# A change to a kernel

A Trainium2 kernel in raw Bass. Each change is traced through the code before it is run; then its result is given, and at the end why.

## The inputs

From the reference program:

~~~python
D_MODEL = 1024
BATCH = 1
SEQ = 256
DEPTH = 1
N_MIXERS = 2
MLSTM_HEADS = 4
MLSTM_DK = 128
MLSTM_DV = D_MODEL // MLSTM_HEADS
MLSTM_CHUNK = 128
QK_WIDTH = MLSTM_HEADS * MLSTM_DK
V_WIDTH = MLSTM_HEADS * MLSTM_DV
N_GATE_COLS = 4 * MLSTM_HEADS
MLSTM_IN_WIDTH = 2 * QK_WIDTH + 2 * V_WIDTH + N_GATE_COLS
FORGET_BIAS = 3.0
POOL_WINDOWS = (2, 4, 8, 16)
POOL_GROUPS = len(POOL_WINDOWS)
POOL_GROUP_WIDTH = D_MODEL // POOL_GROUPS
D_FF = 4 * D_MODEL
PLE_DIM = 256
N_MLSTM_LAYERS = (DEPTH + N_MIXERS - 1) // N_MIXERS
N_POOL_LAYERS = DEPTH // N_MIXERS
EPS = 1e-6
CHUNK = 64
Q_BLOCK = 128
FOX_HEADS = 8
FOX_HEAD_DIM = 64
FOX_WIDTH = FOX_HEADS * FOX_HEAD_DIM
RWKV_HEADS = 8
RWKV_HEAD_DIM = 64
RWKV_WIDTH = RWKV_HEADS * RWKV_HEAD_DIM
W_LORA = 64
A_LORA = 64
G_LORA = 128
GN_EPS = 64e-5
PEER_HEADS = 8
PEER_N_KEYS = 128
PEER_N_EXPERTS = PEER_N_KEYS * PEER_N_KEYS
PEER_HALF = 128
PEER_TOPK = 16
PEER_TOKEN_BLOCK = 128
DN_ALPHA = (2 * DEPTH) ** 0.25
LN_EPS = 1e-5
def setup_inputs(seed=0):
    out = dict(first_inputs(seed))
    for name, value in second_inputs(seed + 1).items():
        if name != "x":
            out[name + "_2"] = value
    return out
def setup_inputs(seed=0):
    import zlib
    import numpy as np
    out = dict(_drawn_inputs(seed))
    spreads = {}
    factors = {'norm_ple': 5.877,
     'ple_gate_b': 26.945,
     'fox_f_bias_2': 38.144,
     'rwkv_w2_2': 8.0,
     'rwkv_k_k_2': 37.732,
     'rwkv_k_a_2': 3.901,
     'rwkv_ln_g_2': 4.872,
     'rwkv_ln_b_2': 33.527,
     'ln1_b_2': 3.963,
     'ln2_b_2': 5.682}
    for name, (base, spread) in spreads.items():
        noise = np.random.default_rng([zlib.crc32(name.encode()), seed]).standard_normal(out[name].shape)
        drawn = base * np.exp(spread * noise) if base else spread * noise
        out[name] = __import__('jax').numpy.asarray(drawn.astype(out[name].dtype))
    for name, factor in factors.items():
        out[name] = (out[name] * factor).astype(out[name].dtype)
    return out
~~~

## The kernel

This version passes the check below. Parts that the changes do not touch are left out, as marked.

~~~python
from contextlib import ExitStack
import concourse.bass as bass
from concourse import mybir
ALU = mybir.AluOpType
ACT = mybir.ActivationFunctionType
F32 = mybir.dt.float32
F32R = mybir.dt.float32r
BF16 = mybir.dt.bfloat16
U32 = mybir.dt.uint32
AX_X = mybir.AxisListType.X
P = 128
S = 256
NT = S // P
# ... lines 14 to 20 left out
FH, FD = 8, 64
# ... lines 22 to 29 left out
PH, NK, TOPK = 8, 128, 16
LISTS = 2 * PH
COUNTS = [
    ("qk", 8), ("v", 8), ("o", 8), ("mix_out", 8), ("w1", 32), ("w2", 32), ("ple_gate", 8), ("ple", 2),
    ("rwkv", RW_CHUNKS), ("fox_qk", 8), ("fox_v", 4), ("gates", 16), ("p_fox", 4), ("p_rwkv", 4), ("w_o", 8),
    ("peer_q", 16), ("keys", 2), ("u", NK), ("v_table", NK),
]
FIRST = {}
_at = 0
for _name, _n in COUNTS:
    FIRST[_name] = _at
    _at += _n
N_ITEMS = _at
RING = 4
# ... lines 44 to 65 left out
def bass_blocks(nc, weights, x_in, p_in, vec_in, rows_in, gate_w_in, lora_in, mb_in, fb_in, out):
    with ExitStack() as ctx:
        base = 16512
        slab = ctx.enter_context(nc.sbuf_tensor("slab", [P, 53208], F32))
        def at(name, shape, dt, offset):
            return nc.alloc_sbuf_tensor_at(name, shape, dt, offset=base + offset)
        H = at("H", [P, NT, D], F32, 0)
        XH = at("XH", [P, KC, S], F32R, 8192)
        XL = at("XL", [P, KC, S], F32R, 16384)
        RAW = at("RAW", [P, RING, D], F32, 24576)
# ... lines 76 to 92 stand in the diff
        A0 = 81664
        M0 = A0 + 114688
        mask_m = at("mask_m", [P, 2, 2, S], F32, M0)
        fpt = at("fpt", [P, 2, 384], F32, M0)
# ... lines 97 to 102 left out
        sel8 = at("sel8", [FH, FH, P], F32, M0 + 10496)
# ... lines 104 to 130 left out
        YFH = at("YFH", [P, 4, S], F32R, A0 + 24576)
        YFL = at("YFL", [P, 4, S], F32R, A0 + 28672)
        YRH = at("YRH", [P, 4, S], F32R, A0 + 32768)
        YRL = at("YRL", [P, 4, S], F32R, A0 + 36864)
# ... lines 135 to 141 stand in the diff
        CR = at("CR", [P, NPAIR, NCH, 2, CH_T], F32, A0 + 49152)
        PK = at("PK", [P, NCH, 2, NPAIR, P], F32, A0 + 57344)
        BKT = at("BKT", [P, NCH, NPAIR, P], F32, A0 + 73728)
        UV = at("UV", [P, NCH, NPAIR, P], F32, A0 + 81920)
# ... lines 146 to 150 left out
        GL = at("GL", [P, NPAIR, NCH], F32, C0 + 7328)
# ... lines 152 to 163 left out
        HS = at("HS", [P, NK, S], F32, A0)
# ... lines 165 to 167 left out
        SC = at("SC", [P, NT, LISTS, NK], F32, R0 + 32768)
# ... lines 169 to 175 left out
        bp = at("bp", [P, PH, TOPK], U32, R0 + 3584)
        bai = at("bai", [P, PH, TOPK], U32, R0 + 4096)
        bbi = at("bbi", [P, PH, TOPK], U32, R0 + 4608)
# ... lines 179 to 189 stand in the diff
        LB2 = at("LB2", [P, D], F32, 20480)
        PS = ctx.enter_context(nc.psum_tensor("PS", [P, 8, 512], F32))
        sems = {}
        def sem(name):
            if name not in sems:
                sems[name] = ctx.enter_context(nc.semaphore(name))
            return sems[name]
        w_landed = [sem(f"w_landed{i}") for i in range(RING)]
        w_hi, w_lo, w_used = sem("w_hi"), sem("w_lo"), sem("w_used")
# ... lines 199 to 204 left out
        def after(name, n=1):
# ... lines 206 to 209 left out
        def _(sp):
            sp.dma_start(H[:, :, :], x_in.rearrange("(t p) d -> p t d", p=P)).then_inc(sem("x_landed"), 16)
            for n in range(RING):
                sp.dma_start(RAW[:, n, :], weights[n]).then_inc(w_landed[n], 16)
            full = (N_ITEMS // RING) * RING
            with sp.Fori(1, N_ITEMS // RING) as i:
                for slot in range(RING):
                    n = i * RING
                    sp.wait_ge(w_lo, n + (slot + 1 - RING))
                    sp.dma_start(RAW[:, slot, :], weights[bass.ds(n + slot, 1)].rearrange("a p d -> p (a d)")).then_inc(w_landed[slot], 16)
            for n in range(full, N_ITEMS):
                sp.wait_ge(w_lo, n + 1 - RING)
                sp.dma_start(RAW[:, n % RING, :], weights[n]).then_inc(w_landed[n % RING], 16)
# ... lines 223 to 227 left out
        def _(pool):
            made = sem("pool_made")
            count = [0]
            def link(ins):
                count[0] += 1
                ins.then_inc(made, 1)
                pool.wait_ge(made, count[0])
# ... lines 235 to 237 left out
            link(nc.gpsimd.memset(ident[:, :], 1.0))
            keep(ident[:, :], [[-1, P]], 0, 1, ALU.is_equal)
            nc.gpsimd.memset(ones_row[:, :], 1.0).then_inc(sem("ident_ready"), 1)
            link(nc.gpsimd.memset(sel4[:, :, :], 1.0))
            keep(sel4[:, :, :], [[-1, MH], [0, P]], 0, 1, ALU.is_equal)
            link(nc.gpsimd.memset(sel8[:, :, :], 1.0))
            keep(sel8[:, :, :], [[-1, FH], [0, P]], 0, 1, ALU.is_equal)
# ... lines 245 to 251 left out
            for half in range(2):
                v = mask_r[64 * half:64 * half + 64, :]
# ... lines 254 to 263 left out
            link(nc.gpsimd.iota(iota_f[:, :], [[1, P]], base=0, channel_multiplier=0,
# ... lines 265 to 270 left out
            full = (N_ITEMS // RING) * RING
# ... lines 272 to 277 left out
        def _(act):
            A = nc.scalar.activation
            feed_at = [0]
            def split_high(n, slot, used=None):
                act.wait_ge(w_landed[slot], landed_value(n))
                if used is not None:
                    act.wait_ge(w_used, used)
                nc.scalar.copy(WH[:, slot, :], RAW[:, slot, :]).then_inc(w_hi, 1)
# ... lines 286 to 292 left out
            def used(n):
                feed(n)
                act.wait_ge(w_used, n + 1)
# ... lines 296 to 302 left out
            def root(r, src, dst, msem):
                act.wait_ge(sem("ms_ready"), msem)
                A(dst, src, ACT.Sqrt).then_inc(sem("sq_ready"), 1)
            def sumsq(r, h_sem, h_val):
                act.wait_ge(sem(h_sem), h_val)
                for t in range(NT):
                    A(XS[:, t, :], H[:, t, :], ACT.Square, accum_out=ST[:, 2 * r + t:2 * r + t + 1]).then_inc(
                        sem("ss_ready"), 1)
            def evac_high(r, gain):
                for c in range(KC):
                    act.wait_ge(sem("tr_ready"), 4 * r + c // 2 + 1)
                    src = PS[:, 4 + c // 2, (c % 2) * S:(c % 2 + 1) * S]
                    A(XH[:, c, :], src, ACT.Copy, scale=col(gain, c) if gain else 1.0).then_inc(sem("xh_ready"), 1)
# ... lines 316 to 318 left out
            nc.scalar.copy(FWH[:, :, :], gw[:, :, 16:24]).then_inc(sem("gwh_ready"), 1)
# ... lines 320 to 325 left out
            A(GA[:, 2:4, :], f2, ACT.Abs).then_inc(sem("g_act"), 1)
            act.wait_ge(sem("g_act"), 1)
            A(GA[:, 2:4, :], GA[:, 2:4, :], ACT.Exp, scale=-1.0).then_inc(sem("g_act"), 1)
            act.wait_ge(sem("g_act"), 2)
            act.wait_ge(sem("consts_ready"), 1)
            A(GA[:, 2:4, :], GA[:, 2:4, :], ACT.Ln, bias=eps_c[0:MH, 0:1]).then_inc(sem("g_act"), 1)
            act.wait_ge(sem("m_ready"), 1)
            A(GA[:, 0:2, :], GA[:, 0:2, :], ACT.Exp, scale=-1.0).then_inc(sem("emt_ready"), 1)
# ... lines 334 to 338 left out
            for e in range(2 * MH):
                act.wait_ge(sem("w_ready"), e + 1)
                A(WE[:, e % 2], WE[:, e % 2], ACT.Exp, scale=-1.0).then_inc(sem("e_ready"), 1)
            act.wait_ge(sem("fin_done"), 2 * MH)
            for t in range(NT):
                for h in range(MH):
                    last = A(XS[:, t, h * MDV:(h + 1) * MDV], hacc[:, t, h * MDV:(h + 1) * MDV], ACT.Square,
                             accum_out=ST[:, 24 + 4 * t + h:25 + 4 * t + h])
# ... lines 347 to 353 left out
            def z_high(m):
                act.wait_ge(sem("zf_ready"), m + 1)
                nc.scalar.copy(ZH[:, m, :], ZF[:, m % 4, :]).then_inc(sem("zh_ready"), 1)
            for m in range(32):
# ... lines 358 to 360 left out
                A(RT[:, m % 4, :], PS[:, 4 + m % 4, 0:S], ACT.Relu).then_inc(sem("relu_ready"), 1)
# ... lines 362 to 369 left out
            nc.scalar.copy(PTH[:, :, :], PS[:, 0, :].rearrange("p (c s) -> p c s", c=2)).then_inc(sem("pth_ready"), 1)
# ... lines 371 to 380 left out
            for m in range(RW_CHUNKS):
# ... lines 382 to 384 left out
                nc.scalar.copy(Z[:, m, 1:S + 1], PS[:, 4 + m % 4, 0:S]).then_inc(sem("b2_out"), 1)
            for m in range(8):
                used(FIRST["fox_qk"] + m)
                nc.scalar.copy(fqk[:, m, :], PS[:, 4 + (RW_CHUNKS + m) % 4, 0:S]).then_inc(sem("b2_out"), 1)
# ... lines 389 to 391 left out
            A(LT[:, 1, :], SH[:, 13, :], ACT.Sigmoid).then_inc(sem("lt_ready"), 1)
            feed(FIRST["fox_v"] + 3)
            act.wait_ge(sem("fr_ready"), 1)
            A(fr[:, 1, :], fr[:, 0, :], ACT.Abs).then_inc(sem("f_act"), 1)
            act.wait_ge(sem("f_act"), 1)
            A(fr[:, 1, :], fr[:, 1, :], ACT.Exp, scale=-1.0).then_inc(sem("f_act"), 1)
            act.wait_ge(sem("f_act"), 2)
            A(fr[:, 1, :], fr[:, 1, :], ACT.Ln, bias=eps_c[0:FH, 0:1]).then_inc(sem("f_act"), 1)
# ... lines 400 to 407 left out
            nc.scalar.copy(GG[:, :, :].rearrange("p c s -> p (c s)"), PS[:, 0:2, :].rearrange("p b n -> p (b n)")).then_inc(
# ... lines 409 to 412 left out
            A(T[1][:, :, :], T[5][:, :, :], ACT.Exp, scale=DECAY)
            A(T[2][:, :, :], T[2][:, :, :], ACT.Exp, scale=-DECAY).then_inc(sem("gdec_ready"), 1)
            def gate_out(g):
                used(FIRST["gates"] + 4 * g + 3)
                for t in range(NT):
                    last = A(SG[:, t, g * 512:(g + 1) * 512], PS[:, 2 * ((g + 1) % 2) + t, :], ACT.Sigmoid)
# ... lines 419 to 424 left out
            def f_exp(h):
                act.wait_ge(sem("fmax_ready"), h + 1)
                s0 = 64 + 8 * (h % 2)
                A(fp[:, h % 2, 0:P], fp[:, h % 2, 0:P], ACT.Exp, bias=ST[:, s0 + 2:s0 + 3], scale=FD ** -0.5,
                  accum_out=ST[:, s0 + 4:s0 + 5])
                A(fp[:, h % 2, P:384], fp[:, h % 2, P:384], ACT.Exp, bias=ST[:, s0 + 3:s0 + 4], scale=FD ** -0.5,
                  accum_out=ST[:, s0 + 5:s0 + 6]).then_inc(sem("fexp_ready"), 1)
            def f_pt(h):
# ... lines 433 to 435 left out
                nc.scalar.copy(fpt[:, h % 2, :], PS[:, 6 + h % 2, 0:384]).then_inc(sem("fpt_ready"), 1)
            for h in range(FH + 1):
                if h < FH:
# ... lines 439 to 441 left out
            act.wait_ge(sem("fo_mm"), FH)
            nc.scalar.copy(YFH[:, :, :].rearrange("p c s -> p (c s)"), PS[:, 0:2, :].rearrange("p b n -> p (b n)")).then_inc(
                sem("yfh_ready"), 1)
            act.wait_ge(sem("bkt_mm"), 1)
            nc.scalar.copy(BKT[:, :, :, :].rearrange("p c q n -> p (c q n)"),
                           PS[:, 0:4, :].rearrange("p b n -> p (b n)")).then_inc(sem("bkt_ready"), 1)
            act.wait_ge(sem("uv_mm"), 1)
            nc.scalar.copy(UV[:, :, :, :].rearrange("p c q n -> p (c q n)"),
                           PS[:, 4:8, :].rearrange("p b n -> p (b n)")).then_inc(sem("uv_ready"), 1)
            for half in range(2):
                for k, (_, _, dst, adds, _) in enumerate(INVERSE):
                    if adds:
                        continue
                    act.wait_ge(sem("inv_mm"), half * len(INVERSE) + k + 1)
                    b = 2 * (k % 4)
                    nc.scalar.copy(inv[dst][:, :, :].rearrange("p u n -> p (u n)"),
                                   PS[0:64, b:b + 2, :].rearrange("p b n -> p (b n)")).then_inc(sem("inv_copied"), 1)
            for c in range(NCH):
                act.wait_ge(sem("u_mm"), c + 1)
                nc.scalar.copy(UV[0:64, c, :, :].rearrange("p q n -> p (q n)"), PS[0:64, 1, :]).then_inc(sem("u_ready"), 1)
                act.wait_ge(sem("y_mm"), c + 1)
                nc.scalar.copy(YT[:, :, c * CH_T:(c + 1) * CH_T],
# ... lines 464 to 466 left out
            nc.scalar.copy(YRH[:, :, :], YC[:, :, :]).then_inc(sem("yrh_ready"), 1)
            feed(FIRST["p_rwkv"] + 3)
            act.wait_ge(w_used, FIRST["p_rwkv"])
# ... lines 470 to 473 left out
            def layer_norm(k, h_val, ms_val):
                act.wait_ge(sem("h_ready"), h_val)
                for t in range(NT):
                    A(XS[:, t, :], H[:, t, :], ACT.Copy, accum_out=ST[:, 80 + 2 * k + t:81 + 2 * k + t]).then_inc(
                        sem("sum_ready"), 1)
                for t in range(NT):
                    act.wait_ge(sem("xc_ready"), 2 * k + t + 1)
                    A(XS[:, t, :], H[:, t, :], ACT.Square, accum_out=ST[:, 88 + 2 * k + t:89 + 2 * k + t]).then_inc(
                        sem("var_ready"), 1)
                root(0, ST[:, 96 + 2 * k:98 + 2 * k], ST[:, 96 + 2 * k:98 + 2 * k], ms_val)
            layer_norm(0, 5, 8)
            evac_high(T_X2, None)
            for m in range(LISTS):
                used(FIRST["peer_q"] + m)
                nc.scalar.copy(QH[:, m, :], PS[:, 4 + m % 4, 0:S]).then_inc(sem("qh_ready"), 1)
            used(FIRST["keys"] + 1)
            for t in range(NT):
                nc.scalar.copy(SC[:, t, :, :].rearrange("p l k -> p (l k)"),
                               PS[:, 4 * t:4 * t + 4, :].rearrange("p b n -> p (b n)")).then_inc(sem("u_bank_free"), 1)
            U0 = FIRST["u"]
            feed(U0 - 1 + 1)
# ... lines 495 to 502 stand in the diff
                        n = 4 * i + RING + c
                        split_high_dyn(U0, n, c)
                    u_evac(i, half, False)
            def split_high_dyn(first, rel, c):
                slot = (first + c) % RING
                act.wait_ge(w_landed[slot], 16 * ((first + c) // RING + 1) + 4 * (rel - c))
                act.wait_ge(w_used, rel + (first + 1 - RING))
                nc.scalar.copy(WH[:, slot, :], RAW[:, slot, :]).then_inc(w_hi, 1)
            with act.Fori(0, NK // 8) as i:
                u_body(i)
            act.wait_ge(sem("bv_ready"), 1)
            A(be[:, :, :, :], be[:, :, :, :], ACT.Exp).then_inc(sem("bexp_ready"), 1)
            act.wait_ge(sem("ijg_ready"), 1)
            act.wait_ge(sem("ijg_mm"), 1)
            nc.scalar.copy(IT[:, :], PS[:, 2, 0:S])
            nc.scalar.copy(JT[:, :], PS[:, 2, S:2 * S])
            nc.scalar.copy(GT[:, :], PS[:, 3, 0:S]).then_inc(sem("ijgT_ready"), 1)
# ... lines 520 to 557 stand in the diff
            layer_norm(1, 7, 9)
        @block.tensor
        def _(pe):
            mm = nc.tensor.matmul
            tp = nc.tensor.transpose
            def transposes(r, src, name, value):
                if value is not None:
                    pe.wait_ge(sem(name), value)
                for c in range(KC):
                    for t in range(NT):
                        last = tp(PS[:, 4 + c // 2, (c % 2) * S + t * P:(c % 2) * S + (t + 1) * P],
                                  src[:, t, c * P:(c + 1) * P], ident[:, :])
                    if c % 2:
                        last.then_inc(sem("tr_ready"), 1)
            def split(pairs, dst, start, stop):
                for k, (a, b) in enumerate(pairs):
                    last = mm(dst, a, b, start=start and k == 0, stop=stop and k == len(pairs) - 1)
                return last
            def form_a(first, groups, per_group, xh, xl, bank=lambda g: 2 * (g % 2), free=None, seed=None, ready=None):
                n = first
                for g in range(groups):
# ... lines 579 to 582 left out
                    for i in range(per_group):
# ... lines 584 to 586 left out
                        for kk in range(2):
                            k = 2 * i + kk
                            wh = WH[:, n % RING, kk * 512:(kk + 1) * 512]
                            wl = WL[:, n % RING, kk * 512:(kk + 1) * 512]
# ... lines 591 to 594 left out
                        last.then_inc(w_used, 1)
                        n += 1
            def form_b(first, count, place, free):
                for m in range(count):
                    n = first + m
                    free(m)
                    pe.wait_ge(w_lo, n + 1)
                    for k in range(KC):
                        wh, wl = WH[:, n % RING, k * P:(k + 1) * P], WL[:, n % RING, k * P:(k + 1) * P]
                        last = split([(wh, XH[:, k, :]), (wh, XL[:, k, :]), (wl, XH[:, k, :])], place(m),
                                     k == 0, k == KC - 1)
                    last.then_inc(w_used, 1)
            def wait(name, value):
                if value > 0:
                    pe.wait_ge(sem(name), value)
# ... lines 610 to 622 left out
            for c in range(4):
                for t in range(NT):
                    last = tp(PS[0:MH, 1 + c // 2, (c % 2) * S + t * P:(c % 2) * S + (t + 1) * P],
                              gtok[:, t, 4 * c:4 * c + 4], ident[:, :])
# ... lines 627 to 790 left out
            for c in range(NCH):
                for q in range(NPAIR):
                    last = tp(PS[:, 4 + c, q * P:(q + 1) * P], BK[:, q, c, :, :].rearrange("p a t -> p (a t)"),
                              ident[:, :])
            last.then_inc(sem("uv_mm"), 1)
            wait("uv_ready", 1)
            for half in range(2):
                wait("inv_in", half + 1)
                adds0 = half * evacuated(len(INVERSE) - 1, True)
                copies0 = half * evacuated(len(INVERSE) - 1, False)
                for k, (a, b, dst, adds, need) in enumerate(INVERSE):
# ... lines 802 to 804 left out
                    X = MINV[:, 2 * half:2 * half + 2, :, :].rearrange("p c u n -> p (c u) n")
                    bank = 2 * (k % 4)
                    for u in range(16):
                        dst = PS[0:64, bank + u // 8, (u % 8) * 64:(u % 8 + 1) * 64]
                        left = X[:, u, :] if a == "X" else inv[a][:, u, :]
                        if b == "I":
                            last = tp(dst, left, ident[0:64, 0:64])
                        else:
                            last = mm(dst, left, X[:, u, :] if b == "X" else inv[b][:, u, :], start=True, stop=True)
                    last.then_inc(sem("inv_mm"), 1)
            wait("inv_added", 2 * evacuated(len(INVERSE) - 1, True))
            for c in range(NCH):
                wait("s_ready", c)
                for q in range(NPAIR):
                    if c:
                        mm(PS[0:64, 0, q * P:(q + 1) * P], CR[:, q, c, 0, :], S2[:, q, :], start=True, stop=True)
                    for h2 in range(2):
                        last = mm(PS[0:64, 0, q * P + 64 * h2:q * P + 64 * h2 + 64], PK[:, c, h2, q, 0:64],
# ... lines 823 to 826 left out
                for q in range(NPAIR):
                    for h2 in range(2):
                        k = q * P + 64 * h2
                        last = mm(PS[0:64, 1, k:k + 64], MINV[:, c, h2 * NPAIR + q, :], ZS[:, k:k + 64], start=True,
# ... lines 831 to 833 left out
                for q in range(NPAIR):
                    last = mm(PS[:, 3, q * P:(q + 1) * P], BKT[:, c, q, :], UV[:, c, q, :], start=True, stop=True)
                last.then_inc(sem("su_mm"), 1)
                wait("yt_ready", c)
                for q in range(NPAIR):
                    if c:
                        mm(PS[:, 2, q * 64:(q + 1) * 64], S2[:, q, :], CR[:, q, c, 1, :], start=True, stop=True)
                    for h2 in range(2):
                        last = mm(PS[64 * h2:64 * h2 + 64, 2, q * 64:(q + 1) * 64], UV[:, c, q, 64 * h2:64 * h2 + 64],
# ... lines 843 to 846 left out
            for b in range(2):
                last = mm(PS[:, 4 + b, :], blk_ones[:, :], YT[:, 2 * b:2 * b + 2, :], start=True, stop=True)
            last.then_inc(sem("gn_mm"), 1)
            wait("ysq_ready", 1)
            for b in range(2):
                last = mm(PS[:, 6 + b, :], blk_ones[:, :], T[0][:, 2 * b:2 * b + 2, :], start=True, stop=True)
# ... lines 853 to 863 left out
            for i in range(2):
                n = FIRST["keys"] + i
                pe.wait_ge(w_lo, n + 1)
                for j in range(LISTS // 2):
                    l = i * (LISTS // 2) + j
                    wh, wl = WH[:, n % RING, j * NK:(j + 1) * NK], WL[:, n % RING, j * NK:(j + 1) * NK]
                    for t in range(NT):
                        h, lo = QH[:, l, t * P:(t + 1) * P], QL[:, l, t * P:(t + 1) * P]
                        last = split([(h, wh), (h, wl), (lo, wh)], PS[:, 4 * t + l // 4, (l % 4) * NK:(l % 4 + 1) * NK],
# ... lines 873 to 879 stand in the diff
                        pe.wait_ge(sem("u_bank_free"), 2 * i + (c // 2 + 1))
                    pe.wait_ge(w_lo, 4 * i + (U0 + c + 1))
                    for k in range(KC):
                        wh, wl = WH[:, slot, k * P:(k + 1) * P], WL[:, slot, k * P:(k + 1) * P]
# ... lines 884 to 889 stand in the diff
            for a in range(3):
                for t in range(NT):
                    k = a * S + t * P
# ... lines 893 to 942 stand in the diff
                pe.wait_ge(w_lo, j + (V0 + 1))
                pe.wait_ge(sem("cl_ready"), j + 1)
                for t in range(NT):
                    h, l = CH[:, c, t * P:(t + 1) * P], CL[:, c, t * P:(t + 1) * P]
                    for half in range(2):
                        wh = WH[:, slot, half * 512:(half + 1) * 512]
# ... lines 949 to 958 stand in the diff
                v_item(NK - 4 + c, c, stop=(c == 3))
        @block.vector
        def _(dve):
# ... lines 962 to 964 left out
            def link(ins):
                steps[0] += 1
                ins.then_inc(step, 1)
                dve.wait_ge(step, steps[0])
            def wait(name, value):
                if value > 0:
                    dve.wait_ge(sem(name), value)
            def used(n):
                dve.wait_ge(w_used, n + 1)
            def mean_eps(dst, src, scale, eps):
                V.tensor_scalar(dst, src, scale, eps, ALU.mult, ALU.add).then_inc(sem("ms_ready"), 1)
            def normed(r, ss_val, root_val):
                wait("ss_ready", ss_val)
                rs = ST[:, 16 + 2 * r:18 + 2 * r]
                mean_eps(rs, ST[:, 2 * r:2 * r + 2], 1.0 / D, EPS)
# ... lines 980 to 986 left out
                                           ALU.subtract).then_inc(sem("xl_ready"), 1)
            def scale_xs(r):
                for t in range(NT):
# ... lines 990 to 997 stand in the diff
            wait("gwh_ready", 1)
            V.tensor_tensor(FWL[:, :, :], gw[:, :, 16:24], plain(FWH[:, :, :]), ALU.subtract)
            V.tensor_tensor(GWL[:, :, :], gw[:, :, :], plain(GWH[:, :, :]), ALU.subtract).then_inc(sem("gwl_ready"), 1)
# ... lines 1001 to 1011 left out
            def qk_copy(m):
                used(FIRST["qk"] + m)
# ... lines 1014 to 1017 left out
            for d in range(2):
                f, i_ = GR[:, 2 * d + 1, :], GR[:, 2 * d, :]
                link(V.scalar_tensor_tensor(GA[:, 0, :], f, 0.0, GA[:, 2 + d, :], ALU.min, ALU.subtract))
                order = slice(None) if d == 0 else slice(None, None, -1)
# ... lines 1022 to 1029 left out
            for g in range(2):
                used(FIRST["v"] + 4 * g + 3)
# ... lines 1032 to 1058 left out
            def finish(e):
# ... lines 1060 to 1062 left out
                den = [ST[:, 44 + 2 * (e % 2) + t:45 + 2 * (e % 2) + t] for t in range(NT)]
# ... lines 1064 to 1071 left out
                both = ST[:, 44 + 2 * (e % 2):46 + 2 * (e % 2)]
# ... lines 1073 to 1167 left out
            V.tensor_scalar(fr[:, 0, :], PS[0:FH, 2, 0:S], fbias[:, 0:1], None, ALU.add).then_inc(sem("fr_ready"), 1)
# ... lines 1169 to 1176 left out
            V.tensor_scalar(fr[:, 2, :], fr[:, 1, :], -float(FD) ** 0.5, None, ALU.mult).then_inc(sem("nc8_ready"), 1)
# ... lines 1178 to 1210 left out
            def f_max(h):
# ... lines 1212 to 1216 left out
                link(V.tensor_tensor_reduce(out=fp[:, h % 2, P:384], in0=PS[:, 4 + h % 2, P:384], in1=mask_f[:, :],
                                            scale=1.0, scalar=3.0 * NEG, op0=ALU.add, op1=ALU.max,
                                            accum_out=ST[:, s0 + 1:s0 + 2]))
                V.tensor_scalar(ST[:, s0 + 2:s0 + 4], ST[:, s0:s0 + 2], -float(FD) ** -0.5, None, ALU.mult).then_inc(
# ... lines 1221 to 1245 left out
            for half in range(2):
# ... lines 1247 to 1252 left out
                V.tensor_tensor(X, inv["P0"][:, :, :], bc(ident[0:64, 0:64]), ALU.add).then_inc(sem("inv_in"), 1)
                wait("inv_in", half + 1)
                for k, (_, _, dst, adds, _) in enumerate(INVERSE):
                    if not adds:
                        continue
                    wait("inv_mm", half * len(INVERSE) + k + 1)
# ... lines 1259 to 1262 left out
                    wait("inv_added", half * evacuated(len(INVERSE) - 1, True) + evacuated(k, True))
# ... lines 1264 to 1300 left out
            for g in range(2):
                wait("xs_ready", 8 + g)
                used(FIRST["p_rwkv"] + 2 * g + 1)
                k = slice(g * 512, (g + 1) * 512)
# ... lines 1305 to 1313 left out
            def layer_norm(k, gain, shift, landed, root_val, ready):
                for t in range(NT):
                    wait("sum_ready", 2 * k + t + 1)
                    m = ST[:, 80 + 2 * k + t:81 + 2 * k + t]
# ... lines 1318 to 1320 left out
                r = ST[:, 96 + 2 * k:98 + 2 * k]
                mean_eps(r, ST[:, 88 + 2 * k:90 + 2 * k], 1.0 / D, LN_EPS)
# ... lines 1323 to 1336 left out
            wait("u_bank_free", NT)
            for t in range(NT):
# ... lines 1339 to 1350 left out
                best(lambda l: SC[:, t, l, :], lambda l: tv[:, l, :], lambda l: ti[:, l, :], LISTS, NK)
                V.tensor_copy(tif[:, :, :], ti[:, :, :])
                pair = tv[:, :, :].rearrange("p (h two) k -> p h two k", two=2)
                shape = [P, PH, TOPK, TOPK]
                link(V.tensor_tensor(cand[:, :, :, :], pair[:, :, 0, :].unsqueeze(3).broadcast_to(shape),
                                     pair[:, :, 1, :].unsqueeze(2).broadcast_to(shape), ALU.add))
# ... lines 1357 to 1363 left out
                for which, place in ((0, baf), (1, bbf)):
                    flat3 = tmp1[:, :, :, :].rearrange("p h k a -> p (h k) a")
                    link(V.tensor_tensor(flat3, iota_f[:, 0:TOPK].unsqueeze(1).broadcast_to([P, P, TOPK]),
                                         place[:, :, :].rearrange("p h k -> p (h k)").unsqueeze(2).broadcast_to(
                                             [P, P, TOPK]), ALU.is_equal))
# ... lines 1369 to 1375 left out
            link(V.tensor_reduce(ST[:, 112:128], both, AX_X, ALU.add))
            link(V.reciprocal(ST[:, 112:128], ST[:, 112:128]))
            for t in range(NT):
                last = V.tensor_tensor(ijg[:, t, 2, :].rearrange("p (h k) -> p h k", h=PH), be[:, t],
                                       ST[:, 112 + 8 * t:120 + 8 * t].unsqueeze(2).broadcast_to([P, PH, TOPK]),
                                       ALU.mult)
            last.then_inc(sem("ijg_ready"), 1)
# ... lines 1383 to 1431 stand in the diff
            for t in range(NT):
                last = V.scalar_tensor_tensor(H[:, t, :], H[:, t, :], DN_ALPHA,
                                              PS[:, 2 * t:2 * t + 2, :].rearrange("p b n -> p (b n)"), ALU.mult, ALU.add)
            last.then_inc(sem("h_ready"), 1)
            layer_norm(1, LG2, LB2, "ln2_landed", 9, "y_ready")
def kernel(**inputs):
# ... lines 1438 to 1448 left out
    fox = 3 * FH * FD + FH
    rw = fox + RW_CHUNKS * P
    parts = {
# ... lines 1452 to 1467 left out
        "keys": a["peer_sub_keys_2"][0].reshape(2, PH, NK, P).transpose(0, 3, 1, 2).reshape(2, P, D),
        "u": a["peer_u_2"][0].reshape(NK, NK, KC, P).transpose(1, 3, 2, 0).reshape(NK, P, D),
        "v_table": a["peer_v_2"][0].reshape(NK, NK, D).transpose(1, 0, 2),
# ... lines 1471 to 1476 left out
    arrays = {
# ... lines 1478 to 1481 left out
        "rows": np.stack([a["norm_final"], a["ple_gate_b"][0], a["ln1_g_2"][0], a["ln1_b_2"][0], a["ln2_g_2"][0],
# ... lines 1483 to 1486 left out
        "fox_bias": a["fox_f_bias_2"][0].reshape(FH, 1),
# ... lines 1488 to 1495 left out
~~~

## The check

Each version is built for the chip and then run in the instruction-level simulator with its race detector on. The run must end, and the outputs must be finite and agree with the reference within bounds. A version can fail by a data race, a semaphore race, a deadlock, NaN or inf, wrong values, a read of memory that it has not written, or a refusal by the build. The simulator fills memory that was never written with NaN and refuses most reads of bytes that still belong to an earlier tile.

## Change 1, to the kernel above

~~~diff
--- before.py
+++ after.py
@@ -76,17 +76,14 @@
         WH = at("WH", [P, RING, D], F32R, 40960)
         WL = at("WL", [P, RING, D], F32R, 57344)
         C0 = 73728
-        ident = at("ident", [P, P], F32, C0)
-        ident_b = at("ident_b", [P, P], BF16, C0 + 512)
-        iota_b = at("iota_b", [P, P], BF16, C0 + 768)
-        iota_f = at("iota_f", [P, P], F32, C0 + 1024)
+        iota_f = at("iota_f", [P, P], F32, C0)
+        ST = at("ST", [P, P], F32, C0 + 512)
+        ident = at("ident", [P, P], F32, C0 + 1024)
         vec = at("vec", [P, N_VEC], F32, C0 + 1536)
-        ST = at("ST", [P, 192], F32, C0 + 1856)
-        ones_row = at("ones_row", [1, P], F32, C0 + 2624)
-        IT = at("IT", [P, S], F32, C0 + 3136)
-        JT = at("JT", [P, S], F32, C0 + 4160)
-        GT = at("GT", [P, S], F32, C0 + 5184)
-        HT = at("HT", [P, S], F32, C0 + 6208)
+        ones_row = at("ones_row", [1, P], F32, C0 + 1856)
+        IT = at("IT", [P, S], F32, C0 + 4160)
+        JT = at("JT", [P, S], F32, C0 + 5184)
+        GT = at("GT", [P, S], F32, C0 + 6208)
         fbias = at("fbias", [FH, 1], F32, C0 + 7232)
         mbias = at("mbias", [MH, 4], F32, C0 + 7264)
         eps_c = at("eps_c", [P, 4], F32, C0 + 7296)
@@ -135,7 +132,7 @@
         fqk = at("fqk", [P, 8, S], F32, A0)
         fv = at("fv", [P, NT, 512], F32, A0 + 32768)
         fp = at("fp", [P, 2, 384], F32, A0 + 36864)
-        fr = at("fr", [FH, 3, S], F32, C0 + 3136)
+        fr = at("fr", [FH, 3, S], F32, C0 + 4160)
         ftok = at("ftok", [P, NT, 8], F32, A0 + 40960)
         lora = at("lora", [P, 2, 512], F32, A0 + 24576)
         BK = at("BK", [P, NPAIR, NCH, 2, CH_T], F32, A0 + 40960)
@@ -179,11 +176,8 @@
         baf = at("baf", [P, PH, TOPK], F32, R0 + 5120)
         bbf = at("bbf", [P, PH, TOPK], F32, R0 + 5632)
         ijg = at("ijg", [P, NT, 3, P], F32, R0 + 6144)
-        A4 = at("A4", [P, 2, 4, P], BF16, 8192)
-        AT4 = at("AT4", [P, 2, 4, P], F32, 10240)
-        hjunk = at("hjunk", [P, 8, P], F32, 14336)
-        A4F = at("A4F", [P, 2, 4, P], F32, 8192)
-        B4F = at("B4F", [P, 2, 4, P], F32, 12288)
+        hot_i = at("hot_i", [P, 2, 2, P], F32, C0 + 1024)
+        hot_j = at("hot_j", [P, 2, 2, NK // 2], F32, C0 + 3072)
         CH = at("CH", [P, RING, S], F32R, 8192)
         CL = at("CL", [P, RING, S], F32R, 12288)
         LG2 = at("LG2", [P, D], F32, 16384)
@@ -495,8 +489,8 @@
             assert feed_at[0] == U0 + RING
             def u_evac(i, half, static):
                 act.wait_ge(w_used, U0 + 4 * i + 2 * half + 2)
-                nc.scalar.copy(HS[:, bass.ds(4 * i + 2 * half, 2), :],
-                               PS[:, half, :].rearrange("p (j s) -> p j s", j=2)).then_inc(sem("u_bank_free"), 1)
+                A(HS[:, bass.ds(4 * i + 2 * half, 2), :], PS[:, half, :].rearrange("p (j s) -> p j s", j=2),
+                  ACT.Gelu).then_inc(sem("u_bank_free"), 1)
             def u_body(i):
                 for half in range(2):
                     for c in (2 * half, 2 * half + 1):
@@ -520,38 +514,28 @@
             with act.Fori(NK // 8, NK // 4) as i:
                 u_body(i)
             feed_at[0] = FIRST["v_table"] + RING
-            def x_evac(q, g, first):
-                act.wait_ge(sem("x_tr"), q + 1)
-                if not first:
-                    act.wait_ge(sem("r_mm"), q - 1)
-                nc.scalar.copy(AT4[:, g, :, :].rearrange("p a n -> p (a n)"),
-                               PS[:, 4 + g, 0:256].bitcast(BF16)).then_inc(sem("at_ready"), 1)
-            for g in range(2):
-                x_evac(g, g, True)
-            with act.Fori(1, S // 8) as i:
-                for g in range(2):
-                    x_evac(2 * i + g, g, False)
-            act.wait_ge(sem("hx_done"), S // 4)
-            A(HT[:, :], HT[:, :], ACT.Gelu).then_inc(sem("gelu_ready"), 1)
+            act.wait_ge(w_used, FIRST["v_table"])
             act.dma_start(LG2[:, :], rows_in[4:5, :].broadcast_to([P, D])).then_inc(sem("ln2_landed"), 16)
             act.dma_start(LB2[:, :], rows_in[5:6, :].broadcast_to([P, D])).then_inc(sem("ln2_landed"), 16)
-            def c_evac(q, g):
-                act.wait_ge(sem("c_mm"), q + 1)
-                nc.scalar.copy(HS[:, :, bass.ds(4 * q, 4)].rearrange("p j a -> p a j"),
-                               PS[:, g, :].rearrange("p (a j) -> p a j", a=4)).then_inc(sem("c_out"), 1)
-            with act.Fori(0, S // 8) as i:
-                for g in range(2):
-                    c_evac(2 * i + g, g)
             V0 = FIRST["v_table"]
             def c_high(j, slot, first=False):
                 if not first:
                     act.wait_ge(w_used, j + (V0 + 1 - RING))
                 nc.scalar.copy(CH[:, slot, :], HS[:, j, :] if isinstance(j, int) else HS[:, bass.ds(j, 1), :].rearrange(
                     "p a s -> p (a s)")).then_inc(sem("ch_ready"), 1)
-            act.wait_ge(sem("c_out"), S // 4)
+            act.wait_ge(sem("gated"), S // 8)
             for c in range(RING):
                 c_high(c, c, True)
-            with act.Fori(0, NK // 4 - 1) as i:
+            with act.Fori(0, NK // 8 - 1) as i:
+                for c in range(4):
+                    split_high_dyn(V0, 4 * i + RING + c, c)
+                    c_high(4 * i + RING + c, c)
+            for c in range(4):
+                split_high_dyn(V0, NK // 2 + c, c)
+            act.wait_ge(sem("gated"), 2 * S // 8)
+            for c in range(4):
+                c_high(NK // 2 + c, c)
+            with act.Fori(NK // 8, NK // 4 - 1) as i:
                 for c in range(4):
                     split_high_dyn(V0, 4 * i + RING + c, c)
                     c_high(4 * i + RING + c, c)
@@ -873,7 +857,18 @@
                                      True, True)
                 last.then_inc(w_used, 1)
             U0 = FIRST["u"]
-            def u_body(i):
+            def gates_of(phase, i, c, first=False):
+                for g in range(2):
+                    pair = 8 * i + (2 * c + g)
+                    if c % 2 == 0 and g == 0 and not first:
+                        pe.wait_ge(sem("gated"), 2 * i + (c // 2 - 1 + phase * (S // 8)))
+                    pe.wait_ge(sem("hot_ready"), pair + (1 + phase * (S // 2)))
+                    for a in range(2):
+                        k = 4 * (c % 2) + 2 * g + a
+                        last = mm(PS[:, 4 + c // 2, k * 64:(k + 1) * 64], hot_i[:, g, a, :], hot_j[:, g, a, :],
+                                  start=True, stop=True)
+                    last.then_inc(sem("gates_mm2"), 1)
+            def u_body(i, phase=None, first=False):
                 for c in range(4):
                     slot = (U0 + c) % RING
                     if c % 2 == 0:
@@ -884,6 +879,8 @@
                         last = split([(wh, XH[:, k, :]), (wh, XL[:, k, :]), (wl, XH[:, k, :])],
                                      PS[:, c // 2, (c % 2) * S:(c % 2 + 1) * S], k == 0, k == KC - 1)
                     last.then_inc(w_used, 1)
+                    if phase is not None:
+                        gates_of(phase, 0 if first else i - NK // 8, c, first)
             with pe.Fori(0, NK // 8) as i:
                 u_body(i)
             wait("ijg_ready", 1)
@@ -893,50 +890,9 @@
                     last = tp(PS[:, 2 + a // 2, (a % 2) * S + t * P:(a % 2) * S + (t + 1) * P], ijg[:, t, a, :],
                               ident[:, :])
             last.then_inc(sem("ijg_mm"), 1)
-            with pe.Fori(NK // 8, NK // 4) as i:
-                u_body(i)
-            def x_transposes(q, g, first):
-                pe.wait_ge(sem("a4_ready"), q + 1)
-                if not first:
-                    pe.wait_ge(sem("at_ready"), q - 1)
-                for a in range(4):
-                    last = tp(PS[:, 4 + g, 64 * a:64 * (a + 1)].bitcast(BF16), A4[:, g, a, :], ident_b[:, :])
-                last.then_inc(sem("x_tr"), 1)
-            def rows(q, g, first):
-                pe.wait_ge(sem("at_ready"), q + 1)
-                if not first:
-                    pe.wait_ge(sem("hx_done"), q - 1)
-                for a in range(4):
-                    t = 4 * q + a
-                    rhs = HS[:, :, t] if isinstance(t, int) else HS[:, :, bass.ds(t, 1)].rearrange("p j a -> p (j a)")
-                    last = mm(PS[:, 6 + g, a * P:(a + 1) * P], AT4[:, g, a, :], rhs, start=True, stop=True)
-                last.then_inc(sem("r_mm"), 1)
-            wait("u_bank_free", 2 + NK // 2)
-            x_transposes(0, 0, True)
-            x_transposes(1, 1, True)
-            rows(0, 0, True)
-            x_transposes(2, 0, False)
-            rows(1, 1, True)
-            with pe.Fori(1, S // 8 - 1) as i:
-                x_transposes(2 * i + 1, 1, False)
-                rows(2 * i, 0, False)
-                x_transposes(2 * i + 2, 0, False)
-                rows(2 * i + 1, 1, False)
-            x_transposes(S // 4 - 1, 1, False)
-            rows(S // 4 - 2, 0, False)
-            rows(S // 4 - 1, 1, False)
-            def coefficients(q, g, first):
-                pe.wait_ge(sem("b4_ready"), q + 1)
-                if not first:
-                    pe.wait_ge(sem("c_out"), q - 1)
-                for a in range(4):
-                    last = mm(PS[:, g, a * P:(a + 1) * P], A4F[:, g, a, :], B4F[:, g, a, :], start=True, stop=True)
-                last.then_inc(sem("c_mm"), 1)
-            for g in range(2):
-                coefficients(g, g, True)
-            with pe.Fori(1, S // 8) as i:
-                for g in range(2):
-                    coefficients(2 * i + g, g, False)
+            u_body(NK // 8, 0, first=True)
+            with pe.Fori(NK // 8 + 1, NK // 4) as i:
+                u_body(i, 0)
             V0 = FIRST["v_table"]
             def v_item(j, c, start=False, stop=False):
                 slot = (V0 + c) % RING
@@ -949,10 +905,14 @@
                         wl = WL[:, slot, half * 512:(half + 1) * 512]
                         last = split([(h, wh), (h, wl), (l, wh)], PS[:, 2 * t + half, :], start, stop)
                 last.then_inc(w_used, 1)
-            wait("c_out", S // 4)
             for c in range(4):
                 v_item(c, c, start=(c == 0))
-            with pe.Fori(1, NK // 4 - 1) as i:
+                gates_of(1, 0, c)
+            with pe.Fori(1, NK // 8) as i:
+                for c in range(4):
+                    v_item(4 * i + c, c)
+                    gates_of(1, i, c)
+            with pe.Fori(NK // 8, NK // 4 - 1) as i:
                 for c in range(4):
                     v_item(4 * i + c, c)
             for c in range(4):
@@ -990,8 +950,6 @@
                     V.tensor_scalar(XS[:, t, :], H[:, t, :], ST[:, 16 + 2 * r + t:17 + 2 * r + t], None,
                                     ALU.mult).then_inc(sem("xs_ready"), 1)
             wait("consts_ready", 1)
-            V.tensor_copy(iota_b[:, :], iota_f[:, :])
-            V.tensor_copy(ident_b[:, :], ident[:, :])
             V.memset(v1[:, :, :, MDV:MDV + 1], 1.0)
             normed(0, 2, 1)
             scale_xs(0)
@@ -1383,49 +1341,52 @@
             wait("ijgT_ready", 1)
             def at_token(x, t):
                 return x[:, t:t + 1] if isinstance(t, int) else x[:, bass.ds(t, 1)]
-            def one_hot_rows(q, g, first):
-                if not first:
-                    dve.wait_ge(sem("x_tr"), q - 1)
-                for a in range(4):
-                    last = V.tensor_scalar(A4[:, g, a, :], iota_b[:, :], at_token(IT, 4 * q + a), None, ALU.is_equal)
-                last.then_inc(sem("a4_ready"), 1)
-            def pick(q, g):
-                dve.wait_ge(sem("r_mm"), q + 1)
-                for a in range(4):
-                    last = V.scalar_tensor_tensor(hjunk[:, 4 * g + a, :], iota_f[:, :], at_token(JT, 4 * q + a),
-                                                  PS[:, 6 + g, a * P:(a + 1) * P], ALU.is_equal, ALU.mult,
-                                                  accum_out=at_token(HT, 4 * q + a))
-                last.then_inc(sem("hx_done"), 1)
-            used(FIRST["v_table"] - 1)
-            one_hot_rows(0, 0, True)
-            one_hot_rows(1, 1, True)
-            with dve.Fori(0, S // 8 - 1) as i:
+            def one_hots(phase, i, c, first=False):
+                half = iota_f[:, phase * (NK // 2):(phase + 1) * (NK // 2)]
                 for g in range(2):
-                    one_hot_rows(2 * i + (g + 2), g, False)
-                    pick(2 * i + g, g)
-            for g in range(2):
-                pick(S // 4 - 2 + g, g)
-            wait("gelu_ready", 1)
-            link(V.tensor_tensor(HT[:, :], HT[:, :], GT[:, :], ALU.mult))
-            def coefficient_rows(q, g, first):
-                if not first:
-                    dve.wait_ge(sem("c_mm"), q - 1)
-                for a in range(4):
-                    t = 4 * q + a
-                    V.tensor_scalar(A4F[:, g, a, :], iota_f[:, :], at_token(IT, t), None, ALU.is_equal)
-                    last = V.tensor_scalar(B4F[:, g, a, :], iota_f[:, :], at_token(JT, t), at_token(HT, t),
-                                           ALU.is_equal, ALU.mult)
-                last.then_inc(sem("b4_ready"), 1)
-            for g in range(2):
-                coefficient_rows(g, g, True)
-            with dve.Fori(1, S // 8) as i:
-                for g in range(2):
-                    coefficient_rows(2 * i + g, g, False)
+                    if not first:
+                        dve.wait_ge(sem("gates_mm2"), 8 * i + (2 * c + g - 1 + phase * (S // 2)))
+                    for a in range(2):
+                        t = 16 * i + (4 * c + 2 * g + a)
+                        V.tensor_scalar(hot_i[:, g, a, :], iota_f[:, :], at_token(IT, t), None, ALU.is_equal)
+                        last = V.tensor_scalar(hot_j[:, g, a, :], half, at_token(JT, t), at_token(GT, t), ALU.is_equal,
+                                               ALU.mult)
+                    last.then_inc(sem("hot_ready"), 1)
+            def gate(phase, i, b):
+                dve.wait_ge(sem("gates_mm2"), 8 * i + (4 * b + 4 + phase * (S // 2)))
+                t = 16 * i + 8 * b
+                tokens = slice(t, t + 8) if isinstance(t, int) else bass.ds(t, 8)
+                hs = HS[:, phase * (NK // 2):(phase + 1) * (NK // 2), tokens]
+                V.tensor_tensor(hs, hs, PS[:, 4 + b, :].rearrange("p (a j) -> p j a", a=8), ALU.mult).then_inc(
+                    sem("gated"), 1)
             def c_low(j, c):
                 dve.wait_ge(sem("ch_ready"), j + 1)
                 hs = HS[:, j, :] if isinstance(j, int) else HS[:, bass.ds(j, 1), :].rearrange("p a s -> p (a s)")
                 V.tensor_tensor(CL[:, c, :], hs, plain(CH[:, c, :]), ALU.subtract).then_inc(sem("cl_ready"), 1)
-            with dve.Fori(0, NK // 4) as i:
+            wait("u_bank_free", NT + NK // 4)
+            for c in range(4):
+                one_hots(0, 0, c, first=(c == 0))
+                if c % 2:
+                    gate(0, 0, c // 2)
+            with dve.Fori(1, S // 16) as i:
+                for c in range(4):
+                    one_hots(0, i, c)
+                    if c % 2:
+                        gate(0, i, c // 2)
+            wait("u_bank_free", NT + NK // 2)
+            for c in range(4):
+                c_low(c, c)
+            with dve.Fori(0, S // 16 - 1) as i:
+                for c in range(4):
+                    one_hots(1, i, c)
+                    if c % 2:
+                        gate(1, i, c // 2)
+                    c_low(4 * i + RING + c, c)
+            for c in range(4):
+                one_hots(1, S // 16 - 1, c)
+                if c % 2:
+                    gate(1, S // 16 - 1, c // 2)
+            with dve.Fori(S // 16, NK // 4) as i:
                 for c in range(4):
                     c_low(4 * i + c, c)
             used(N_ITEMS - 1)
~~~

### Trace

1. The hunks in order:
   - Constants are relaid from `C0`: `iota_f`, `ST` (192 to 128 columns), `ident`, `ones_row`, `IT`, `JT`, `GT`. `HT`, `ident_b` and `iota_b` go.
   - `fr` moves to `C0 + 4160`.
   - `A4`, `AT4`, `hjunk`, `A4F` and `B4F` go; `hot_i` and `hot_j` come.
   - ACT `u_evac` applies Gelu. The evacuation loops go. `c_high` is split into two halves behind `gated`.
   - PE gets `gates_of` on banks 4 and 5, interleaved with the second half of u and the first half of v. The row and coefficient products go.
   - DVE drops two bf16 copies. `one_hots`, `gate` and interleaved `c_low` replace pick and coefficients.

2. Layout in bytes from `C0`: `iota_f` 0–512, `ST` 512–1024, `ident` 1024–1536, `vec` from 1536 to at most 1856, `ones_row` 1856–2368. `hot_i` is 2·2·128·4 = 2048, so 1024–3072. `hot_j` is 2·2·64·4 = 1024, so 3072–4096. `IT` 4160–5184, `JT` to 6208, `GT` to 7232, where `fbias` starts. `fr` is 3072 bytes, 4160–7232. The printed `ST` columns end at 128 (`ST[:, 112:128]`; layer norm reaches 100). Uses in left-out lines cannot be tested.

3. `hot_i` lies over `ident`, `vec` and `ones_row`. Is any of them read later? The last printed `ident` read is the `ijg` transposes, ending in `ijg_mm`. ACT waits for that, copies, and increments `ijgT_ready`. DVE passes `wait("ijgT_ready", 1)` before its first `one_hots`. The printed `vec` use by `evac_high` is before that on ACT, and the second layer norm takes gain and shift from `LG2` and `LB2`. No printed later line reads the three names, so the alias closes.

4. Are the new products the right mathematics? The u table is laid out as j, P, KC, i, so `HS` has i on partitions, j next, then token. `hot_i[s, i]` and `hot_j[s, j]` have the 128 selected slots on partitions. The matmul gives G[i, j] = Σ over slots of gate at (i, j). Gelu(h)·G equals the former scatter of Gelu(h)·g, repeats across heads included. Before Gelu, `h` is finite everywhere, so the unselected entries become zero. Phase 1 compares `JT` with `iota_f[:, 64:128]`, values 64–127, as needed.

5. Token placement: `k = 4 * (c % 2) + 2 * g + a` runs 0..7 per bank, 64 columns each, filling 512. Token is 16i + 4c + 2g + a, so bank 4+b has tokens 16i + 8b + k. `gate` views the bank as `p j a` of [128, 64, 8], and `HS[:, half, tokens]` has that shape. Bank and indices agree. Each matmul is a complete group with `start=True`; the PSUM page says such a start clears bits, not data, so neighbouring columns keep their values.

6. Hot buffer counts: pair p = 8i + 2c + g, reused at p+2. DVE waits for `gates_mm2` ≥ p−1, meaning pair p−2 complete. Trip i=0, c=1, g=0: 1. Trip i=7, c=2, g=1: 60 for p=61. Phase 1, i=0, c=0: 127 then 128. PE waits for `hot_ready` ≥ p+1, with phase offset S//2 = 128 = 16·8. The last value is 256. Both directions are ordered.

7. Bank counts: `gated` goes 1 for (0,b0), 2 for (0,b1), 3 for (1,b0). PE at c=0 waits 2i−1 and at c=2 waits 2i. For i=1: 1 and 2. For phase 1, i=0: 31 and 32; phase 0 ends at 32. `gate` waits 8i+4b+4: for (0,b0) 4, for (15,b1) 128. DVE therefore never reads a bank PE is writing; bank 4 is read while PE may write bank 5.

8. Is `HS` ready and unshared? Two SC increments plus 16·2 evacuations give 34 = `NT + NK // 4`, so j 0–63 are written before phase 0. The second u loop writes j 64–127, disjoint from the gated half. Phase 1 waits 66, all 64 evacuations plus two. While phase 1 alters j 64–127, `c_high` and `c_low` read only up to 4·14+4+3 = 63. ACT reads j ≥ 64 after `gated` ≥ 64, and `c_low` follows `ch_ready`. The in-place multiply has identical output and input patterns, with one PSUM input only.

9. Does phase 0 hang? PE does item 64, then needs `hot_ready` 1. DVE needs only the first 34 `u_bank_free`, already due from the first loop. DVE's gate for b0 needs four pairs, which PE issues at c=0 and 1; those items depend on weight feeding and evacuation, not on DVE results beyond the hots. PE at i=17 waits `gated` 1, already available without newer PE work. No cycle.

10. Does phase 1 hang? ACT waits `w_used` V0, then `gated` 32, and makes CH 0–3. DVE makes CL 0–3. PE does v item 0, then needs `hot_ready` 129; DVE's hots at c=0 need 127 and 128, already met. DVE then waits `ch_ready` 5; ACT makes it after `w_used` V0+1, which item 0 gives before its gates. At c=1 DVE's gate waits 132, from PE items 0 and 1; CL 1 already exists. At i=14 DVE ends with CL 63. PE i=15 does items 60–63 with the remaining four `one_hots`. ACT splits weights 64–67 on `w_used` V0+61..V0+64, then waits `gated` 64, DVE's last gate. `c_high(64..67)` follows, and DVE's `Fori(16, 32)` begins at j=64. The chain advances.

11. Weight count: the second u loop splits up to relative item 4·31+4+3 = 131, v items 0–3. The first v loop covers 4–63, the straight part 64–67, the last loop 68–127. Each index occurs once. The rings of `CH` and `CL` are protected by the same `w_used`, one item back per slot.

12. Does `CH` or the `LG2`/`LB2` load overwrite `XH` or `XL` under the u matmuls? ACT passes `act.wait_ge(w_used, FIRST["v_table"])` before both; `c_low` follows `ch_ready`. Banks 0 and 1 pass from `u_evac` to v because `cl_ready` comes after DVE's wait of 66. Banks 2 and 3 were copied out before `ijgT_ready`. No collision.

13. Operand legality: both pointer scalars of `hot_j` are fp32, matmul operands are both F32, outputs are fp32 PSUM columns. Gelu from PSUM to SBUF is a plain ACTIVATE. Removed `a4_ready`, `r_mm`, `c_mm`, `c_out` and `gelu_ready` lose their printed waits and increments together.

14. No fault follows from the printed lines. The riskiest access is `hot_i` over `ident`, closed by `wait("ijgT_ready", 1)`; the remaining doubt is left-out `ST` columns above 127 or left-out aliases in the moved constants. The forecast is a pass.

Verdict before the run: it passes the check (chance of passing: 83 in 100).

### Result

The version passed the check.

## Why change 1 passed

A near version deadlocked:

~~~text
DeadlockException: Deadlock detected!
simulate(): machine quiescent with 15 timeline(s) still parked — deadlock:
  Core 0: DVE waits for ACT, ACT waits for PE, PE waits for DVE.
  The program has branches, so an instruction said to be still to come may never run.
  Core 0: DVE is stuck at I-9268 (FusedRegOps, just before kernel.py:1365): ch_ready (Sem187) is 64 and must be >= 65. ACT I-1681 (TensorCopy, kernel.py:524) would add 1, but comes 4 instructions after I-1675, where ACT is stuck; 7 more instructions would add to it.
[cut]
~~~

From that version to this one:

~~~diff
--- before.py
+++ after.py
@@ -1377,5 +1377,5 @@
             for c in range(4):
                 c_low(c, c)
-            with dve.Fori(0, S // 16) as i:
+            with dve.Fori(0, S // 16 - 1) as i:
                 for c in range(4):
                     one_hots(1, i, c)
@@ -1383,5 +1383,9 @@
                         gate(1, i, c // 2)
                     c_low(4 * i + RING + c, c)
-            with dve.Fori(S // 16 + 1, NK // 4) as i:
+            for c in range(4):
+                one_hots(1, S // 16 - 1, c)
+                if c % 2:
+                    gate(1, S // 16 - 1, c // 2)
+            with dve.Fori(S // 16, NK // 4) as i:
                 for c in range(4):
                     c_low(4 * i + c, c)
~~~

The riskiest place is the last phase 1 trip, i = 15, where DVE in the near version both gates and runs `c_low`. ACT copies `CH` items 64 and up only after `act.wait_ge(sem("gated"), 2 * S // 8)`, that is 64, and `gated` stands at 62 when that trip begins.

The near version let `dve.Fori(0, S // 16)` run that trip with `c_low(4 * i + RING + c, c)`, so at c = 0 DVE asked for j = 64. The message agrees: `ch_ready` is 64 and must be >= 65. DVE was therefore held before its `one_hots` for c = 1.

By the printed counts, PE finishes v item 61, then needs those hots. ACT has split weights 64 and 65 and likely stands at weight 66, which needs `w_used` V0+63. That fits the message: ACT waits for PE, PE waits for DVE, and the copy comes 4 instructions after ACT's stuck point. The later wait for `gated` 64 would also have closed a cycle.

The passing version stops the mixed loop at `S // 16 - 1`, whose last `c_low` is 63. It runs trip 15 with only `one_hots` and `gate`, and starts `c_low` at 64 with `dve.Fori(S // 16, NK // 4)`. The rule, from the code: on an in-order queue, a wait must not precede the work on which its own increment depends.

The trace in hindsight. The forecast was right. Step 10 decided it: it ran trip 15, found that DVE "ends with CL 63" at i = 14, and saw the last gates run before `c_low` at 64. Recomputed: `c_low` reaches 4·14+4+3 = 63, the splits wait for `w_used` V0+61 to V0+64, and `gated` ends at 32+32 = 64.

Steps 2 and 3 rested in part on left-out lines: `ST` columns above 127 and further readers of `ident`, `vec` or `ones_row`. The pass settles those doubts for the simulator; nothing was run on a chip.

To carry over. When a change interleaves a producer and a consumer in one engine's loop and splits the data in halves, run the trip at the boundary by hand: the first consumer item of the second half must not stand before the last producer step that its feeding engine waits for.
